# A change to a kernel

A Trainium2 kernel in Tile. Each change is traced through the code before it is run; then its result is given, and at the end why.

## The inputs

From the reference program:

~~~python
D_MODEL = 1024
BATCH = 1
SEQ = 512
DEPTH = 2
CHUNK = 64
N_MIXERS = 2
N_LAYERS_A = (DEPTH + N_MIXERS - 1) // N_MIXERS
N_LAYERS_B = DEPTH // N_MIXERS
CONV_A_WIDTH = 31
CONV_B_WIDTH = 3
N_GROUPS = 4
EXPERTS_PER_GROUP = 8
N_EXPERTS = N_GROUPS * EXPERTS_PER_GROUP
TOP_K = 2
D_EXPERT = D_MODEL // 2
ROUTE_BLOCK = 128
ALPHA = (2.0 * DEPTH) ** 0.25
BETA = (8.0 * DEPTH) ** -0.25
LN_EPS = 1e-5
kernel_name = "hybrid_conv_hmoe_deepnorm_adaln"
_drawn_inputs = setup_inputs
def setup_inputs(seed: int = 0) -> dict:
    key = jax.random.key(seed)
    ks = jax.random.split(key, 26)
    D, F = D_MODEL, D_EXPERT
    nrm = lambda k, shape, s: jax.random.normal(k, shape, jnp.float32) * s
    return {
        "x": nrm(ks[0], (BATCH, SEQ, D), 1.0),
        "c": nrm(ks[1], (BATCH, D), 1.0),
        "ada_w": nrm(ks[2], (DEPTH, D, 6 * D), 0.5 * D ** -0.5),
        "ada_b": nrm(ks[3], (DEPTH, 6 * D), 0.01),
        "a_w_in": nrm(ks[4], (N_LAYERS_A, D, 2 * D), D ** -0.5),
        "a_b_in": nrm(ks[5], (N_LAYERS_A, 2 * D), 0.01),
        "a_w_dw": nrm(ks[6], (N_LAYERS_A, CONV_A_WIDTH, D), CONV_A_WIDTH ** -0.5),
        "a_b_dw": nrm(ks[7], (N_LAYERS_A, D), 0.01),
        "a_ln_g": 1.0 + nrm(ks[8], (N_LAYERS_A, D), 0.01),
        "a_ln_b": nrm(ks[9], (N_LAYERS_A, D), 0.01),
        "a_w_out": nrm(ks[10], (N_LAYERS_A, D, D), BETA * D ** -0.5),
        "a_b_out": nrm(ks[11], (N_LAYERS_A, D), 0.01),
        "b_w_in": nrm(ks[12], (N_LAYERS_B, D, 3 * D), D ** -0.5),
        "b_w_dw": nrm(ks[13], (N_LAYERS_B, CONV_B_WIDTH, D), CONV_B_WIDTH ** -0.5),
        "b_w_out": nrm(ks[14], (N_LAYERS_B, D, D), BETA * D ** -0.5),
        "mix_ln_g": 1.0 + nrm(ks[15], (DEPTH, D), 0.01),
        "mix_ln_b": nrm(ks[16], (DEPTH, D), 0.01),
        "ffn_ln_g": 1.0 + nrm(ks[17], (DEPTH, D), 0.01),
        "ffn_ln_b": nrm(ks[18], (DEPTH, D), 0.01),
        "r_w_group": nrm(ks[19], (DEPTH, D, N_GROUPS), D ** -0.5),
        "r_b_group": nrm(ks[20], (DEPTH, N_GROUPS), 0.01),
        "r_w_expert": nrm(ks[21], (DEPTH, D, N_EXPERTS), D ** -0.5),
        "r_b_expert": nrm(ks[22], (DEPTH, N_EXPERTS), 0.01),
        "e_w_gate": nrm(ks[23], (DEPTH, N_EXPERTS, D, F), D ** -0.5),
        "e_w_up": nrm(ks[24], (DEPTH, N_EXPERTS, D, F), D ** -0.5),
        "e_w_down": nrm(ks[25], (DEPTH, N_EXPERTS, F, D), BETA * F ** -0.5),
    }
def setup_inputs(seed=0):
    import zlib
    import numpy as np
    out = dict(_drawn_inputs(seed))
    spreads = {}
    factors = {'a_b_in': 7.358,
     'a_b_dw': 4.652,
     'a_ln_g': 5.368,
     'a_ln_b': 7.573,
     'a_b_out': 3.825,
     'mix_ln_b': 2.744,
     'ffn_ln_g': 2.949,
     'ffn_ln_b': 8.099,
     'r_b_group': 4.645,
     'r_b_expert': 6.759}
    for name, (base, spread) in spreads.items():
        noise = np.random.default_rng([zlib.crc32(name.encode()), seed]).standard_normal(out[name].shape)
        drawn = base * np.exp(spread * noise) if base else spread * noise
        out[name] = __import__('jax').numpy.asarray(drawn.astype(out[name].dtype))
    for name, factor in factors.items():
        out[name] = (out[name] * factor).astype(out[name].dtype)
    return out
~~~

## The kernel

This version passes the check below. Parts that the changes do not touch are left out, as marked.

~~~python
from collections import deque
from contextlib import ExitStack
from itertools import zip_longest
import concourse.bass as bass
import concourse.tile as tile
from concourse import mybir
from concourse._compat import with_exitstack
F32 = mybir.dt.float32
F32R = mybir.dt.float32r
BF = mybir.dt.bfloat16
I32 = mybir.dt.int32
AF = mybir.ActivationFunctionType
OP = mybir.AluOpType
AX = mybir.AxisListType
ET = mybir.EngineType
D = 1024
SEQ = 512
KD = 8
NQ = 4
DEPTH = 2
NE = 32
NG = 4
CAP = 64
TAPS = 31
ALPHA = (2.0 * DEPTH) ** 0.25
EPS = 1e-5
RING = 6
NW2 = 21
LAST = 4
FREE = 2
BIG = 1e30
FAR = 4096.0
PASSES = ((2, 2), (1, 1, 1, 1), (4,), (2, 2), (3, 1), (2, 2), (3, 1), (2, 1, 1), (2, 2), (3, 1), (2, 2), (3, 1),
          (2, 2), (1, 1, 1, 1))
NP = len(PASSES)
SLOTS = [n for p in PASSES for n in p]
FIRST = [sum(len(p) for p in PASSES[:g]) for g in range(NP)]
RANKS = [-2, -1] + [0] * (NE - 2)
for _r, _p in enumerate(sorted(range(2, NE), key=lambda p: (-SLOTS[p], p))):
    RANKS[_p] = _r
STEPS = (0, 1, 1, 1, 1, 1, 1, 0)
SHIFT = ((1, 1), (1, 3), (1, 5), (0, 0))
TAPS_PE = (0, 0, 0, 0, 0, 0, 0, 10)
TAPS_G = (12, 12, 12, 12, 12, 11, 11, 6)
@with_exitstack
def trunk_kernel(ctx: ExitStack, tc: tile.TileContext, x, c, ada_w, ada_b, a_w_in, a_b_in, a_w_dw, a_b_dw,
                 a_ln_g, a_ln_b, a_w_out, a_b_out, b_w_in, b_w_dw, b_w_out, mix_ln_g, mix_ln_b, ffn_ln_g,
                 ffn_ln_b, r_w_group, r_b_group, r_w_expert, r_b_expert, e_w_gate, e_w_up, e_w_down, out,
                 dbg=None, stop=None):
    nc = tc.nc
    sb = ctx.enter_context(tc.tile_pool(name="sb", bufs=1))
    pp = ctx.enter_context(tc.tile_pool(name="pp", bufs=1, space=bass.MemoryType.PSUM))
    ctx.enter_context(tc.manual_schedule())
    V, S, G, PE = nc.vector, nc.scalar, nc.gpsimd, nc.tensor
    def T(shape, dt, tag, bufs=1):
        return sb.tile(shape, dt, name=tag, tag=tag, bufs=bufs)
    def W(shape, dt=F32):
        return sb.tile(shape, dt, name="w2", tag="w2", bufs=NW2)
    def M(shape, dt=F32):
        return sb.tile(shape, dt, name="w4", tag="w4", bufs=4)
    PB = {"a": 4, "b": 2, "c": 2}
    def P(tag, shape=(128, 512)):
        return pp.tile(list(shape), F32, name="p" + tag, tag=tag, bufs=PB[tag])
    def bc(ap, shape):
        return ap.to_broadcast(shape)
    todo, have = deque(), deque()
    state = {"out": 0}
    ids = {}
    def pump(n=RING):
        while todo and state["out"] < n:
            have.append(todo.popleft()())
            state["out"] += 1
    def unit():
        return have.popleft()
    def done(n=1):
        state["out"] -= n
        pump()
    def R(shape):
        return sb.tile(shape, F32, name="ring", tag="ring", bufs=RING)
    def u_ada(i, r, kp):
        def f():
            t = R([128, 2, 2048])
            nc.sync.dma_start(t, ada_w[i, kp * 256:(kp + 1) * 256, r * 2048:(r + 1) * 2048]
                              .rearrange("(k p) n -> p k n", p=128))
            return t
        return f
    def u_ada1(i, v, kq):
        def f():
            t = R([128, 4, D])
            w = ada_w[i, kq * 512:(kq + 1) * 512, v * D:(v + 1) * D].rearrange("(k p) n -> p k n", p=128)
            for z in (slice(0, 3), slice(3, 4)) if kq else (slice(0, 4),):
                nc.sync.dma_start(t[:, z], w[:, z])
            return t
        return f
    def u_ain(q):
        def f():
            t = R([128, KD, 2, 256])
            for h in (1, 0):
                nc.sync.dma_start(t[:, :, h, :], a_w_in[0, :, h * D + q * 256:h * D + q * 256 + 256]
                                  .rearrange("(k p) n -> p k n", p=128))
            return t
        return f
    def u_bin(nb):
        def f():
            t = R([128, 3, KD, 128])
            for z, part in enumerate((1, 2, 0)):
                nc.sync.dma_start(t[:, z], b_w_in[0, :, part * D + nb * 128:part * D + nb * 128 + 128]
                                  .rearrange("(k p) n -> p k n", p=128))
            return t
        return f
    def u_out(w, h):
        def f():
            t = R([128, 4, D])
            nc.sync.dma_start(t, w[h * 512:(h + 1) * 512, :].rearrange("(k p) n -> p k n", p=128))
            return t
        return f
    def experts(i, g):
        if g == 0:
            return [slice(0, 1), slice(1, 2)]
        if (i, g) not in ids:
            ids[i, g] = [bass.ds(nc.values_load(ids[i][:1, p:p + 1], engines=[ET.SP], min_val=0, max_val=NE - 1), 1)
                         for p in range(FIRST[g], FIRST[g] + len(PASSES[g]))]
        return ids[i, g]
    def parts_of_pass(n):
        return [(s, z, h) for h in range(2) for z in range(2) for s in range(n)] + \
               [(s, 2, u) for u in range(2) for s in range(n)]
    def u_pass(i, g, j):
        def f():
            t = R([128, 2, 2048])
            n = 2 * j + (FREE if g == 1 else 0)
            for y, (s, z, h) in enumerate(parts_of_pass(len(PASSES[g]))[n:n + 2]):
                w = (e_w_gate, e_w_up, e_w_down)[z][i, experts(i, g)[s]]
                nc.sync.dma_start(t[:, y], w.rearrange("o (p h k) n -> h p (o k n)", h=2, k=2 if z == 2 else 4)[h])
            return t
        return f
    def small_parts(i):
        res = []
        for s, z, h in parts_of_pass(len(PASSES[1]))[:FREE]:
            w = (e_w_gate, e_w_up, e_w_down)[z][i, experts(i, 1)[s]].rearrange("o (p h k) n -> h p (o k) n", h=2, k=4)[h]
            res.append([W([128, 512]) for _ in range(4)])
            for k in range(4):
                nc.sync.dma_start(res[-1][k], w[:, k, :])
        return res
    def u_last(i, d):
        def f():
            n = len(PASSES[-1])
            t = R([128, n, 2, 512])
            for s, e in enumerate(experts(i, NP - 1)):
                nc.sync.dma_start(t[:, s], e_w_down[i, e].rearrange("o (p h k) n -> h p (o k) n", h=2, k=2)
                                  [1][:, :, d * 512:(d + 1) * 512])
            return t
        return f
    def q_ada(i, r):
        return [u_ada(i, r, kp) for kp in range(4)]
    todo += [u_ada1(0, 1, 0), u_ada1(0, 1, 1), u_ain(0), u_ada1(0, 0, 0), u_ada1(0, 0, 1)]
    rest = deque(q_ada(0, 1) + [u_ada1(0, v, kq) for v in (4, 5) for kq in range(2)])
    for nb, n in enumerate(STEPS):
        todo += [u_ain(nb // 2)] if nb and nb % 2 == 0 else []
        todo += [rest.popleft() for _ in range(n)]
    for i in range(DEPTH):
        if i == 1:
            todo += [u_bin(nb) for nb in range(2)]
            for nb in range(2, KD):
                todo += [u_ada1(1, 1 + nb // 2, nb % 2), u_bin(nb)]
        else:
            todo += [rest.popleft()]
        todo += [u_out((a_w_out, b_w_out)[i][0], h) for h in range(2)]
        todo += list(rest) if i == 0 else []
        todo += [u_ada1(1, v, kq) for v in ((1, 0), (5,))[i] for kq in range(2)]
        for g in range(NP):
            n = len(PASSES[g])
            if g < NP - 1:
                todo += [u_pass(i, g, j) for j in range(3 * n - (FREE // 2 if g == 1 else 0))]
            else:
                todo += [u_pass(i, g, j) for j in range(5 * n // 2)] + [u_last(i, d) for d in range(2)]
    rows = [W([128, 128]) for _ in range(5)]
    RC = {}
    def prow(E, t, r, ap):
        n = ap.shape[0]
        E.dma_start(rows[t][r:r + n, :], ap)
        return r + n
    r = prow(nc.sync, 0, 0, c.rearrange("o (r p) -> (o r) p", p=128))
    prow(nc.sync, 0, r, ada_b.rearrange("l (r p) -> (l r) p", p=128))
    X = T([128, NQ, D], F32, "X")
    nc.sync.dma_start(X, x[0].rearrange("(q p) d -> p q d", p=128))
    pump(1)
    r = 0
    for name, ap in (("b_in", a_b_in), ("b_dw", a_b_dw), ("ln_g", a_ln_g), ("ln_b", a_ln_b), ("b_out", a_b_out),
                     ("mg", mix_ln_g), ("mb", mix_ln_b), ("fg", ffn_ln_g), ("fb", ffn_ln_b)):
        RC[name] = r
        r = prow(nc.sync, 1, r, ap.rearrange("l (r p) -> (l r) p", p=128))
        if name == "b_out":
            pump(2)
    n1 = r
    prow(nc.sync, 2, 0, a_w_dw[0, :16].rearrange("k (r p) -> (k r) p", p=128))
    prow(nc.sync, 3, 0, a_w_dw[0, 16:].rearrange("k (r p) -> (k r) p", p=128))
    prow(nc.sync, 4, 0, b_w_dw[0].rearrange("k (r p) -> (k r) p", p=128))
    pump()
    def half(q, h):
        return X[:, q, h * 512:(h + 1) * 512]
    def load_router(i):
        t = W([128, KD, NG + NE])
        S.dma_start(t[:, :, :NG], r_w_group[i].rearrange("(k p) n -> p k n", p=128))
        S.dma_start(t[:, :, NG:], r_w_expert[i].rearrange("(k p) n -> p k n", p=128))
        return t
    def fold_router(i, rw, aff, off):
        p = P("b")
        for k in range(KD):
            PE.matmul(p[:, :NG + NE], bc(off[:, k:k + 1], [128, 128]), rw[:, k, :], start=k == 0, stop=k == KD - 1)
        def finish():
            V.tensor_add(rb[:, i, :], rb[:, i, :], p[:, :NG + NE])
            V.tensor_mul(rw, rw, bc(aff[:, :, None], [128, KD, NG + NE]))
        return finish
    def by_rows(aff, off):
        p = P("b")
        t = W([8, 256])
        for z, a in enumerate((aff, off)):
            PE.transpose(p[:8, z * 128:(z + 1) * 128], a, ident)
        S.activation(t.rearrange("k (a z j) -> k z a j", z=2, j=8),
                     p[:8, :256].rearrange("k (z a j) -> k z a j", z=2, j=8), AF.Copy)
        r = T([128, 2, 8], F32, "aff8")
        for k in range(KD):
            nc.sync.dma_start(r[16 * k:16 * k + 16].rearrange("p z j -> p (z j)"),
                              t[k:k + 1, :].rearrange("o (a y) -> o a y", y=16))
        return r[:, 0], r[:, 1]
    IOTA = dict(allow_small_or_imprecise_dtypes=True)
    jp = W([128, 128], I32)
    G.iota(jp, pattern=[[1, 128]], base=0, channel_multiplier=-1)
    ident = T([128, 128], F32, "ident")
    V.tensor_scalar(ident, jp, 0.0, None, op0=OP.is_equal)
    before = T([128, 128], BF, "before")
    V.tensor_scalar(before, jp, 0.0, None, op0=OP.is_gt)
    ones_b = T([128, 128], BF, "ones_b")
    V.memset(ones_b, 1.0)
    mw = W([128, 128])
    V.memset(mw, 1.0 / D)
    ones = T([128, 32], F32, "ones")
    V.memset(ones, 1.0)
    few = T([128, 6], F32, "few")
    epst, warm, shb = few[:, 0:1], few[:, 1:2], few[:, 2:6]
    V.memset(epst, EPS)
    U = T([128, KD * SEQ], F32, "RC")
    ut = [U[:, (nb % 4) * 544:(nb % 4) * 544 + TAPS - 1 + SEQ] for nb in range(KD)]
    for nb in range(4):
        G.memset(ut[nb][:, :TAPS - 1], 0.0)
    slot = T([128, 128], F32, "slot")
    G.iota(slot, pattern=[[1, 128]], base=0, channel_multiplier=0, **IOTA)
    rev = T([128, NE], F32, "rev")
    G.iota(rev, pattern=[[-1, NE]], base=NE, channel_multiplier=0, **IOTA)
    lim = T([1, 8], F32, "lim")
    G.iota(lim, pattern=[[CAP, 8]], base=0, channel_multiplier=0, **IOTA)
    ecol = T([NE, 4], F32, "ecol")
    G.iota(ecol[:, 0:1], pattern=[[0, 1]], base=0, channel_multiplier=1, **IOTA)
    V.tensor_scalar(ecol[:, 1:2], ecol[:, 0:1], -1.0, float(NE), op0=OP.mult, op1=OP.add)
    V.tensor_scalar(ecol[:, 2:3], ecol[:, 0:1], 2.0, None, op0=OP.is_ge)
    V.tensor_scalar(ecol[:, 3:4], ecol[:, 0:1], 2.0, 0.0, op0=OP.subtract, op1=OP.min)
    rank = T([NE, NE], BF, "rank")
    cap = T([1, NE], BF, "cap")
    for p in range(NE):
        G.memset(rank[:, p:p + 1], float(RANKS[p]))
        G.memset(cap[:, p:p + 1], 32.0 * SLOTS[p])
    side = {}
    for kind in set(PASSES):
        if len(kind) > 1:
            t = side[kind] = T([128, len(kind)], F32, "side%d" % (len(side),))
            V.memset(t, 0.0)
            o = 0
            for s, n in enumerate(kind):
                for _ in range(n):
                    V.memset(t[o:o + 32, s:s + 1], 1.0)
                    o += 32
    rb = T([128, DEPTH, NG + NE], F32, "rb")
    for i in range(DEPTH):
        G.dma_start(rb[:, i, :NG], bc(r_b_group[i:i + 1, :], [128, NG]))
        G.dma_start(rb[:, i, NG:], bc(r_b_expert[i:i + 1, :], [128, NE]))
    colA = T([128, 104], F32, "colA")
    colP = T([128, n1], F32, "colP")
    dwc = W([128, TAPS * 8])
    dwb = T([128, 24], F32, "dwb")
    def columns(t, n, dst):
        p = P("b")
        PE.transpose(p[:, :n], rows[t][:n, :], ident[:n, :n])
        S.activation(dst, p[:, :n], AF.Copy)
    def pcol(name, j, n=1):
        return colP[:, RC[name] + j:RC[name] + j + n]
# ... lines 286 to 292 left out
        def __init__(self, i, v, tag, n=2):
            self.i, self.v, self.n, self.tag, self.k, self.p = i, v, n, tag, 0, None
# ... lines 295 to 307 left out
        def copy(self):
            self.s = W([128, 256 * self.n])
            S.activation(self.s, self.p, AF.Copy)
            return self
# ... lines 312 to 325 left out
        def __init__(self, i, v, tag, room):
            super().__init__(i, v, tag, 1)
            self.acc, self.s = room[:2], room[2][:, :256]
        def step(self):
            w = unit()
            for kk in range(4):
                for h in range(2):
                    src, a = w[:, kk, h * 512:(h + 1) * 512], self.acc[h]
                    if self.k == 0:
                        V.tensor_scalar(a, src, cact[:, :1], None, op0=OP.mult)
                    else:
                        V.scalar_tensor_tensor(a, src, cact[:, self.k:self.k + 1], a, op0=OP.mult, op1=OP.add)
                self.k += 1
            done()
            return self
        def copy(self):
            self.p = P(self.tag, (128, 256))
            for j in range(4):
                PE.matmul(self.p[32 * j:32 * j + 32, :], ones, self.acc[j // 2][:, j % 2 * 256:j % 2 * 256 + 256],
                          start=True, stop=True)
            S.activation(self.s, self.p, AF.Copy)
            return self
    class AdaP(AdaV):
        def __init__(self, i, v, tag, room):
            super().__init__(i, v, tag, room)
            self.z, self.w, self.at = room[3:], None, 0
        def step(self, n):
            for j in range(self.at, min(16, self.at + n)):
                if j % 8 == 0:
                    self.w = unit()
                src, a = self.w[:, j % 8 // 2, j % 2 * 512:j % 2 * 512 + 512], self.acc[j % 2]
                z = a if j < 2 else self.z[j % len(self.z)]
                S.activation(z, src, AF.Copy, scale=cact[:, j // 2:j // 2 + 1])
                if j >= 2:
# ... lines 360 to 363 left out
    def mod(i, v):
        return mods[i][:, v * 8:v * 8 + 8]
    def affine(g, b, sc, sh):
        a = T([128, KD], F32, "affA", 2)
        o = T([128, KD], F32, "affB", 2)
        V.tensor_mul(a, g, sc)
        V.tensor_mul(o, b, sc)
        V.tensor_add(o, o, sh)
        return a, o
    def row(cols, scale=1.0, tag="b"):
        res = []
        for h in range(2):
            p = P(tag)
            for b in range(4):
                PE.transpose(p[:, b * 128:(b + 1) * 128], bc(cols[:, h * 4 + b:h * 4 + b + 1], [128, 128]), ident)
            res.append(W([128, 512]))
            S.activation(res[h], p, AF.Copy, scale=scale)
        return res
    def split(hi, lo, x, E=None):
        S.activation(hi, x, AF.Copy)
        (E or V).tensor_sub(lo, x, hi.bitcast(F32))
    def mm3(p, ah, al, bh, bl, start, stop):
        PE.matmul(p, ah, bh, start=start, stop=False)
        PE.matmul(p, ah, bl, start=False, stop=False)
        PE.matmul(p, al, bh, start=False, stop=stop)
    def spread(halves, then=None, between=None):
        st = T([128, 2, 6], F32, "bst", 2)
        for h in range(2):
            V.bn_stats(st[:, h, :], halves[h])
            if between and not h:
                between()
        mv = T([128, 4], F32, "mv", 2)
        V.bn_aggr(mv[:, 0:2], st)
        if then:
            then()
        S.activation(mv[:, 2:3], mv[:, 1:2], AF.Sqrt, bias=epst, scale=1.0)
        return mv
    def invert(mv):
        V.reciprocal(mv[:, 2:3], mv[:, 2:3])
        V.tensor_scalar(mv[:, 3:4], mv[:, 0:1], mv[:, 2:3], -1.0, op0=OP.mult, op1=OP.mult)
    def ln(q, then=None):
        mv = spread([half(q, 0), half(q, 1)], then)
        invert(mv)
        for h in range(2):
            if h:
                V.tensor_scalar(half(q, h), half(q, h), mv[:, 2:3], mv[:, 3:4], op0=OP.mult, op1=OP.add)
            else:
                S.activation(half(q, h), half(q, h), AF.Identity, bias=mv[:, 3:4], scale=mv[:, 2:3])
    def to_channels(q, a, o):
        res = []
        for h in range(2):
            p = P("c", (128, 4, 128))
# ... lines 416 to 419 left out
            for b in range(4):
# ... lines 421 to 423 left out
                else:
                    V.tensor_scalar(t[:, b, :], p[:, b, :], a[:, k:k + 1], o[:, k:k + 1], op0=OP.mult, op1=OP.add)
            res.append(t)
        return res
    def scale_rows(q, a, o):
        for h in range(2):
            G.tensor_mul(half(q, h), half(q, h), a[h])
            G.tensor_add(half(q, h), half(q, h), o[h])
    class Out:
        def __init__(self, grow, inner):
            self.w, self.grow, self.ws, self.u, self.ready = [unit(), unit()], grow, {}, {}, -1
            self.inner = inner
        def fold(self, k):
            self.ws[k] = []
            for h in range(2):
                z = self.w[k // 4][:, k % 4, h * 512:(h + 1) * 512]
                if self.inner:
                    G.tensor_mul(z, z, self.grow[h])
                hi = W([128, 512], F32R)
                S.activation(hi, z, AF.Copy)
                self.ws[k].append((hi, W([128, 512], F32R), z))
        def low(self, k):
            self.ready = k
            for hi, lo, z in self.ws[k]:
                V.tensor_sub(lo, z, hi.bitcast(F32))
            if k % 4 == 3:
                done()
        def early(self, k, u):
            t = W([128, 512], F32R), W([128, 512], F32R)
            split(*t, u)
            self.u[k] = t
        def run(self, uT, pre, uh, ul, extra, turn, copies, logits, choose, fill, hook):
            def u(k):
                if k not in self.u:
                    pre(k)
                    S.activation(uh[:, k, :], uT[k // 2][:, k % 2, :], AF.Copy)
            def u_low(k):
                if k not in self.u:
                    V.tensor_sub(ul[:, k, :], uT[k // 2][:, k % 2, :], uh[:, k, :].bitcast(F32))
                    self.u[k] = uh[:, k, :], ul[:, k, :]
            def prod(k, q, halves=(0, 1)):
                qs = slice(q * 128, (q + 1) * 128)
                ukh, ukl = self.u[k]
                for h in halves:
                    mm3(acc[q, h], ukh[:, qs], ukl[:, qs], *self.ws[k][h][:2], start=k == 0, stop=k == KD - 1)
            last = range(KD - LAST, KD)
            u(0)
# ... lines 471 to 513 left out
                def then():
                    if q >= 2:
                        copies(q - 2)
                        hook("high", q - 1)
# ... lines 518 to 553 left out
    def columns_of_taps():
        for t, n, dst in ((1, n1, colP), (2, 128, dwc[:, :128]), (3, 120, dwc[:, 128:]), (4, 24, dwb)):
            columns(t, n, dst)
    class Shift:
        def spread(self):
            self.c = W([128, KD, 32])
            V.tensor_copy(self.c, bc(mod(0, 0)[:, :, None], [128, KD, 32]))
        def step(self, w):
            p = P("b", (128, 128))
            for k in range(KD):
                for j in range(4):
                    z = slice(j % 2 * 128, j % 2 * 128 + 128)
                    PE.matmul(p[32 * j:32 * j + 32, :], self.c[:, k, :], w[:, k, j // 2, z],
                              start=k == 0, stop=k == KD - 1)
            self.s = W([128, 128])
            S.activation(self.s, p, AF.Copy)
        def finish(self):
            q = P("b", (128, 128))
            PE.transpose(q, self.s, ident)
            V.tensor_add(shb.rearrange("p (h e) -> p h e", h=2),
                         q.rearrange("p (h e r) -> p h e r", h=2, r=32)[:, :, :, 0],
                         pcol("b_in", 0, 16).rearrange("p (h e) -> p h e", h=2)[:, :, :2])
    uT = [M([128, 2, SEQ]) for _ in range(4)]
    vt = [uT[k // 2][:, k % 2, :] for k in range(KD)]
    def conv(nb):
        u = ut[nb]
        def src(j):
            return u[:, j:j + SEQ], dwc[:, j * 8 + nb:j * 8 + nb + 1]
# ... lines 582 to 594 left out
        t = W([128, 512])
        for n, j in enumerate(range(ng + ne, TAPS)):
            a, wj = src(j)
            if n == 1 and nb >= 2:
                V.scalar_tensor_tensor(acc[n], a, wj, m0, op0=OP.mult, op1=OP.subtract)
            elif n < 2:
# ... lines 601 to 608 left out
    def build_diag(nb):
        diag[nb] = [W([128, 4, 128]) for _ in range(0, TAPS_PE[nb], 4)]
        for j in range(TAPS_PE[nb]):
            t = TAPS_G[nb] + j
            S.activation(diag[nb][j // 4][:, j % 4, :], ident, AF.Copy, scale=dwc[:, t * 8 + nb:t * 8 + nb + 1])
    def moments(k):
        sq = W([128, 512])
        S.activation(sq, vt[k], AF.Square)
        for z, src in enumerate((vt[k], sq)):
            for q in range(NQ):
                PE.matmul(pm[32 * q:32 * q + 32, z, :], mw[:, 32 * q:32 * q + 32], src[:, q * 128:(q + 1) * 128],
                          start=k == 0 and z == 0, stop=k == KD - 1 and z == 1)
    def gate(nb):
        pg, pa = pga[nb]
        b = shb if nb < 2 else pcol("b_in", 0, 16)
        sg = W([128, 512])
        S.activation(sg, pg, AF.Sigmoid, bias=b[:, 2 + nb:3 + nb] if nb < 2 else b[:, 8 + nb:9 + nb], scale=1.0)
        V.scalar_tensor_tensor(ut[nb][:, TAPS - 1:], pa, b[:, nb:nb + 1], sg, op0=OP.add, op1=OP.mult)
# ... lines 627 to 714 left out
    maps = by_rows(aff, off)
    res = Out(grow, False)
    room = R([128, 8, 512])
    side_ada = AdaP(1, 1, "c", [room[:, n] for n in range(6)])
    res.fold(0)
    rsb = [P("a") for _ in range(2)]
    for z in range(2):
# ... lines 722 to 724 left out
    def add_bias(q):
        for h in range(2):
            G.tensor_add(half(q, h), half(q, h), gb[h])
    def conv_norm(k):
        V.tensor_mul(vt[k], vt[k], rsb[0])
        V.tensor_add(vt[k], vt[k], rsb[1])
        S.activation(vt[k], vt[k], AF.Silu, bias=pcol("ln_b", k), scale=pcol("ln_g", k))
        if k == 0:
            for z in range(2):
                t = W([128, 512])
                if z:
                    V.tensor_copy(t, rsb[z])
                else:
                    S.activation(t, rsb[z], AF.Copy)
                rsb[z] = t
    pre = conv_norm
    for i in range(DEPTH):
        small = W([128, 512])
        def part(o, *shape):
            n = 1
            for d in shape:
                n *= d
            t = small[:, o:o + n]
            return t if len(shape) == 1 else t.rearrange("p (a b) -> p a b", a=shape[0])
        go, ge = part(144, NQ, NG), part(160, NQ, NG)
        m1, m2, w1, kk = [part(176 + 16 * n, NQ, NG) for n in range(4)]
        gm, gw, kg = [part(240 + 4 * n, NQ) for n in range(3)]
        O = T([128, NQ, NE], BF, "r_O")
# ... lines 753 to 756 left out
        def turn(q):
            hr[q] = [P("b", (128, 4, 128)) for _ in range(2)]
            for k in range(KD):
                PE.transpose(hr[q][k // 4][:, k % 4, :], X[:, q, k * 128:(k + 1) * 128], ident)
        def copies(q):
            for h in range(2):
                t = W([128, 4, 128])
                if h and q == NQ - 1:
                    V.tensor_copy(t, hr[q][h])
                else:
                    S.activation(t, hr[q][h], AF.Copy)
                hr[q][h] = t
        def logits(q):
            p = P("a")
            for k in range(KD):
                PE.matmul(p[:, :3 * (NG + NE)].rearrange("p (r n) -> p r n", r=3), hr[q][k // 4][:, k % 4, :],
                          bc(rw[:, k, None, :], [128, 3, NG + NE]), start=k == 0, stop=k == KD - 1)
            V.tensor_add(Lg[:, q, :], p[:, :NG], rb[:, i, :NG])
            V.tensor_add(Ew[:, q, :], p[:, NG:NG + NE], rb[:, i, NG:])
# ... lines 776 to 779 left out
        def first_max(dst, m, src, kk):
            sh = list(src.shape)
            V.tensor_reduce(m, src, axis=AX.X, op=OP.max)
            yield
            V.tensor_tensor(dst, src, bc(m[:, :, None], sh), op=OP.is_equal)
            yield
            V.tensor_mul(dst, dst, bc(rev[:, None, NE - sh[2]:], sh))
            yield
            V.tensor_reduce(kk, dst, axis=AX.X, op=OP.max)
            yield
            V.tensor_tensor(dst, dst, bc(kk[:, :, None], sh), op=OP.is_equal)
        def choose():
            for _ in zip_longest(first_max(e1, Fl(m1), El, Fl(kk)), first_max(go, gm, Lg, kg)):
                pass
            V.scalar_tensor_tensor(Ew, o1, -BIG, Ew, op0=OP.mult, op1=OP.add)
            for _ in first_max(e2, Fl(m2), El, Fl(kk)):
                pass
            V.tensor_add(O, o1, o2)
            V.tensor_mul(by_group(O), by_group(O), bc(go[:, :, :, None], [128, NQ, NG, NE // NG]))
        def by_group(t):
            return t.rearrange("p q (g e) -> p q g e", g=NG)
        def hook(what, q):
            qs = slice(q * 128, (q + 1) * 128)
            hi, lo, x = nh[:, :, qs], nl[:, :, qs], X[:, q, :].rearrange("p (n k) -> p k n", k=KD)
            if what == "high":
                S.activation(hi, x, AF.Copy)
            else:
                V.tensor_sub(lo, x, hi.bitcast(F32))
        res.run(uT, pre, nh, nl, None if i else add_bias, turn, copies, logits, choose, flex, hook)
        cnt = P("b")
        for q in range(NQ):
# ... lines 811 to 820 left out
        VW = W([128, 2, NQ, NE])
        V.scalar_tensor_tensor(VW[:, 0], pos[:, :, :NE], FAR, O, op0=OP.add, op1=OP.mult)
        V.tensor_scalar(VW[:, 0], VW[:, 0], -FAR, None, op0=OP.add)
        def hits(dst, e):
            V.tensor_tensor(dst, bc(slot[:, None, :dst.shape[2]], dst.shape), bc(e[:, :, None], dst.shape),
                            op=OP.is_equal)
        def onehot(t, g, at):
            o = s = 0
            while s < len(PASSES[g]):
                n = PASSES[g].count(PASSES[g][s])
                c = 32 * PASSES[g][s]
                e = FIRST[g] + s
                sh = [128, t.shape[1], n, c]
                V.tensor_tensor(t[:, :, o:o + n * c].rearrange("p q (n c) -> p q n c", c=c),
                                bc(slot[:, None, None, :c], sh), bc(at[:, :, e:e + n, None], sh), op=OP.is_equal)
                s += n
                o += n * c
        def pair(Q, at, passes=(0, 1), t=None):
            t = t or [W([128, 2, 256], F32R) for _ in range(2)]
            for h in range(2):
                for j in passes:
                    onehot(t[h][:, :, j * 128:j * 128 + 128], 2 * Q + j, at[:, 2 * h:2 * h + 2])
            return t
        def oh(Q, q, j=None):
            r = ohs[Q][q // 2][:, q % 2, :]
            return r if j is None else r[:, j * 128:j * 128 + 128]
        def xe(Q, k, j=None):
            r = xes[Q][k // 4][:, k % 4, :]
            return r if j is None else r[:, j * 128:j * 128 + 128]
        def gather(Q, k0, n=2):
            if k0 == 0:
                xes.append([M([128, 4, 256]) for _ in range(2)])
            ps = [P("c", (128, 2, 256)) for _ in range(n // 2)]
            for part, src in enumerate((nh, nl)):
                for k in range(k0, k0 + n):
                    for q in range(NQ):
                        PE.matmul(ps[(k - k0) // 2][:, k % 2], src[:, k, q * 128:(q + 1) * 128], oh(Q, q),
                                  start=q == 0 and part == 0 and k % 2 == 0, stop=q == NQ - 1 and part == 1 and k % 2 == 1)
            affe, offe = maps
            for p in ps:
                k = k0
                S.activation(xe(Q, k), p[:, 0], AF.Identity, bias=offe[:, k:k + 1], scale=affe[:, k:k + 1])
                k = k0 + 1
                V.tensor_scalar(xe(Q, k), p[:, 1], affe[:, k:k + 1], offe[:, k:k + 1], op0=OP.mult, op1=OP.add)
                k0 += 2
# ... lines 866 to 879 left out
        def by_expert(z):
            p = P("a")
            for q in range(NQ):
                PE.transpose(p[:NE, q * 128:(q + 1) * 128], VW[:, z, q, :], ident)
            t = W([NE, 512])
            S.activation(t, p[:NE, :], AF.Copy)
            return t
        def by_place(t, tag):
            p = P("a", (128, NQ, 128))
            for q in range(NQ):
                PE.matmul(p[:, q, :NE], t[:, q * 128:(q + 1) * 128], perm, start=True, stop=True)
            d = T([128, NQ, NE], F32, tag)
            V.tensor_copy(d, p[:, :, :NE])
            return d
# ... lines 894 to 936 left out
        def counts():
            V.tensor_tensor(nbf[:, 0], bc(lim[:, None, :], [1, NE, 8]), bc(cap[:, :, None], [1, NE, 8]), op=OP.add)
            V.tensor_tensor(nbf[:, 1], bc(pid[:1, NE:2 * NE, None], [1, NE, 8]), nbf[:, 0], op=OP.is_gt)
            nbs = W([1, NE + 1])
            V.tensor_reduce(nbs[:, :NE], nbf[:, 1], axis=AX.X, op=OP.add)
            V.tensor_reduce(nbs[:, NE:], nbs[:, :NE], axis=AX.X, op=OP.max)
            V.tensor_copy(nbi, nbs)
        def slots_of(ohq, e, kind, C=None):
            n = len(kind)
            p = P("c")
            for q in range(NQ):
                PE.matmul(p[:, :4 * n], ohq(q), Wd[:, q, 4 * e:4 * e + 4 * n], start=q == 0, stop=q == NQ - 1)
            w = T([128, 10], F32, "ws", 4)
            if n == 1:
                V.tensor_reduce(w[:, 8:9], p[:, :2], axis=AX.X, op=OP.add)
            else:
                V.scalar_tensor_tensor(w[:, :2 * n].rearrange("p (n z) -> p n z", z=2),
                                       p[:, :4 * n].rearrange("p (n z) -> p n z", z=4)[:, :, :2], 1.0,
                                       bc(side[kind][:, :, None], [128, n, 2]), op0=OP.mult, op1=OP.mult,
                                       accum_out=w[:, 8:9])
            V.tensor_copy(w[:, 9:10], p[:, 2:3])
            if C is None:
                C = W([128, 512], F32R)
            for q in range(NQ):
                V.tensor_scalar(C[:, q * 128:(q + 1) * 128], slot, 128.0 * q, w[:, 9:10], op0=OP.add, op1=OP.is_equal)
            return w[:, 8:9], C
        def add_out(q, d, p):
            V.tensor_add(half(q, d), half(q, d), p)
        def combine(pend, j):
            if pend is not None:
                C, ys = pend
                q, d = divmod(j, 2)
                p = P("b")
                for z in range(2):
                    PE.matmul(p, C[:, q * 128:(q + 1) * 128], ys[d][z], start=z == 0, stop=z == 1)
                add_out(q, d, p)
        def block(e, rest, eid, tiles):
            (C, yh, yl, oh), (xa, xb), ox, wt = tiles
            t = oh.rearrange("p (q c) -> p q c", q=NQ)
            for s in range(2):
                hits(t[:, :, s * CAP:(s + 1) * CAP], rest)
            w, _ = slots_of(lambda q: t[:, q, :], e, (4,), C)
            for h, xt in enumerate((xa, xb)):
                p = P("c")
                for q in range(NQ):
                    for z, src in enumerate((nh, nl)):
                        PE.matmul(p.rearrange("p (k n) -> p k n", n=128), t[:, q, :],
                                  src[:, 4 * h:4 * h + 4, q * 128:(q + 1) * 128], start=q == 0 and z == 0,
                                  stop=q == NQ - 1 and z == 1)
                S.activation(xt, p, AF.Copy)
                p = P("c", (128, 4, 128))
                for b in range(4):
                    PE.transpose(p[:, b, :], xt[:, b * 128:(b + 1) * 128], ident)
                affe, offe = maps
                for b in range(4):
                    k = h * 4 + b
                    S.activation(ox[h][:, b], p[:, b, :], AF.Identity, bias=offe[:, k:k + 1], scale=affe[:, k:k + 1])
            p = P("c")
            for k in range(KD):
                for z, src in enumerate((e_w_gate, e_w_up)):
                    S.dma_start(wt[:, z, :], src[i, eid].rearrange("o (p k) n -> k p (o n)", k=KD)[k])
                for f in range(2):
                    PE.matmul(p[f * 64:f * 64 + 64, :], ox[k // 4][:, k % 4, :CAP], wt[:, :, f * 256:(f + 1) * 256],
                              start=k == 0, stop=k == KD - 1)
            S.activation(xa[:, :256], p[:, :256], AF.Silu)
            V.tensor_mul(xa[:, :256], xa[:, :256], p[:, 256:])
            p = P("c")
            for b in range(2):
                PE.transpose(p[:, b * 128:(b + 1) * 128], xa[:, b * 128:(b + 1) * 128], ident)
            V.tensor_copy(xb[:, :256], p[:, :256])
            p = P("c")
            for f in range(4):
                o = f % 2 * 128 + f // 2 * 64
                S.dma_start(wt.rearrange("p a b -> p (a b)"),
                            e_w_down[i, eid, f * 128:(f + 1) * 128, :].rearrange("o p n -> p (o n)"))
                for d in range(2):
                    PE.matmul(p[d * 64:d * 64 + 64, :], xb[:, o:o + 64], wt[:, d, :], start=f == 0, stop=f == 3)
            for d in range(2):
                z = slice(d * 64, d * 64 + 64)
                V.scalar_tensor_tensor(xa[z], p[z], w[z], GF[d][z], op0=OP.mult, op1=OP.mult)
            split(yh, yl, xa)
            for q in range(NQ):
                for d in range(2):
                    p = P("b")
                    z = slice(d * 64, d * 64 + 64)
                    for j in range(2):
                        PE.matmul(p, C[z, q * 128:(q + 1) * 128], (yh, yl)[j][z], start=j == 0, stop=j == 1)
                    add_out(q, d, p)
        def blocks(j):
            return nc.values_load(nbi[:1, j:j + 1], min_val=0, max_val=SEQ // CAP)
        def beyond():
            most = blocks(NE)
            with tc.If(most > 0):
                tiles = ([W([128, 512], F32R) for _ in range(4)], [W([128, 512]) for _ in range(2)],
                         [W([128, 4, 128]) for _ in range(2)], M([128, 2, 512]))
                for e in range(NE):
                    n = blocks(e)
                    with tc.If(n > 0):
                        eid = bass.ds(nc.values_load(ids[i][:1, e:e + 1], engines=[ET.Activation], min_val=0,
                                                     max_val=NE - 1), 1)
                        V.tensor_scalar(rest, Vd[:, :, e], float(CAP - 32 * SLOTS[e]), None, op0=OP.add)
                        with tc.For_i(0, n):
                            V.tensor_scalar(rest, rest, -float(CAP), None, op0=OP.add)
                            block(e, rest, eid, tiles)
        sums = {}
        def residual(q, tag):
            sums[q] = [P(tag), P(tag)]
            for d in range(2):
                PE.matmul(sums[q][d], ident, half(q, d), start=True, stop=False)
        pend = None
        ahead_parts = small_parts(i)
        for g, kind in enumerate(PASSES):
            Q, j = g // 2, g % 2
            ns = len(kind)
            wide = kind[0] if len(set(kind)) == 1 else 1
            cols, o = [], 0
            for s, n in enumerate(kind):
                for _ in range(n // wide):
                    cols.append((s, 32 * o, 32 * (o + wide)))
                    o += wide
            ohq = lambda q: oh(Q, q, j)
            if g == NP - 1:
                beyond()
            tiles, free = [], 0
            def piece(y):
                if g == 1:
                    y -= FREE
                    if y < 0:
                        return ahead_parts[y + FREE]
                while len(tiles) <= y // 2:
                    tiles.append(unit())
                return tiles[y // 2][:, y % 2].rearrange("p (k n) -> p k n", k=4)
            def release(y):
                nonlocal free
                if g == 1:
                    y -= FREE
                while 2 * free + 2 <= y:
                    done()
                    free += 1
            pgu = [P("a"), P("a")]
            for t in range(2 * KD):
                z, k = t // 4 % 2, t // 8 * 4 + t % 4
                if t % 4 == 0:
                    w = [piece(t // 4 * ns + s) for s in range(ns)]
                for s, a, b in cols:
                    PE.matmul(pgu[z][a:b, :], xe(Q, k, j)[:, a:b],
                              w[s][t % 4] if isinstance(w[s], list) else w[s][:, t % 4, :], start=k == 0,
                              stop=k == KD - 1)
                if t % 4 == 3:
                    release((t // 4 + 1) * ns)
                if g == 1:
                    if t == 1:
                        arow, brow = row(pcol("mg", i * 8, 8), ALPHA), row(pcol("mb", i * 8, 8), ALPHA)
                        for q in range(NQ):
                            scale_rows(q, arow, brow)
                    if t in (3, 6):
                        gather(1, 0 if t == 3 else 2)
                    for item in {7: (0,), 9: (1, 2), 11: (3, 4), 13: (5, 6)}.get(t, ()):
                        combine(pend, item)
                elif t in (4, 8, 12):
                    combine(pend, t // 2 - 2)
                    combine(pend, t // 2 - 1)
                if g == 0:
                    if t in (1, 4):
                        gather(0, {1: 4, 4: 6}[t])
                    elif t == 6:
                        weigh()
                    elif t == 11:
                        counts()
                        ohs.append(pair(1, Vd))
                if i == 0 and g == NP - 1 and t == 1:
                    nxt_aff = affine(pcol("fg", 0, 8), pcol("fb", 0, 8), mod(1, 1), mod(1, 0))
                if i == DEPTH - 1 and g == NP - 1 and t == 13:
                    arow, brow = row(pcol("fg", i * 8, 8)), row(pcol("fb", i * 8, 8))
                if t == 12 and g:
                    ws, C = slots_of(ohq, FIRST[g], kind)
            hid = W([128, 512])
            S.activation(hid, pgu[0], AF.Silu)
            if g == NP - 1:
                S.activation(warm, epst, AF.Sqrt)
            V.tensor_mul(hid, hid, pgu[1])
            if g > 1:
                combine(pend, 6)
            combine(pend, 7)
            def ahead(n):
                if 0 < Q < NP // 2 - 1:
                    gather(Q + 1, 4 * j + 2 * n)
                elif g == 1:
                    gather(1, 4 + 2 * n)
            if g == 0:
                GF = row(mod(i, 5))
                t = by_expert(1)
            ahead(0)
            pt = P("b")
            for b in range(4):
                PE.transpose(pt[:, b * 128:(b + 1) * 128], hid.rearrange("p (n f) -> p f n", f=4)[:, b], ident)
            hT = W([128, 512])
            V.tensor_copy(hT, pt)
            if g == 0:
                Wd = places(t)
            ahead(1)
            pd = [P("a"), P("a")]
            for u in range(2):
                last = g == NP - 1 and u == 1
                if last:
                    w = [unit(), unit()]
                    w = [[w[d][:, s] for d in range(2)] for s in range(ns)]
                else:
                    w = [piece((4 + u) * ns + s) for s in range(ns)]
                    w = [[v.rearrange("p (f d) n -> p f d n", d=2)[:, :, d] for d in range(2)] for v in w]
                for x in range(4):
                    f, d = (x % 2, x // 2) if last else (x // 2, x % 2)
                    for s, a, b in cols:
                        PE.matmul(pd[d][a:b, :], hT[:, (2 * u + f) * 128 + a:(2 * u + f) * 128 + b], w[s][d][:, f, :],
                                  start=u + f == 0, stop=u + f == 2)
                    if g == NP - 1 and x % 2 and 2 * u + x // 2 < 2 + i:
                        residual(2 * u + x // 2, ("ba", "bca")[i][2 * u + x // 2])
                if last:
                    done(2)
                else:
                    release((5 + u) * ns)
            if g == 0:
                ws, C = slots_of(ohq, FIRST[g], kind)
            ys = [W([128, 512]) for _ in range(2)]
            for d in range(2):
                V.scalar_tensor_tensor(ys[d], pd[d], ws, GF[d], op0=OP.mult, op1=OP.mult)
            for d in range(2):
                y = W([128, 512], F32R), W([128, 512], F32R)
                split(*y, ys[d])
                ys[d] = y
            pend = (C, ys)
            if j == 1 and Q + 2 < NP // 2:
                ohs.append(pair(Q + 2, Vd))
        if dbg is not None and stop == f"moe{i}":
            for j in range(8):
                combine(pend, j)
            nc.sync.dma_start(dbg.rearrange("(q p) d -> p q d", p=128), X)
            return
        C, ys = pend
        mvs = {}
        def total(q):
            for d in range(2):
                for z in range(2):
                    PE.matmul(sums[q][d], C[:, q * 128:(q + 1) * 128], ys[d][z], start=False, stop=z == 1)
        if i == DEPTH - 1:
            for n in range(NQ + 1):
                if n < NQ:
                    total(n)
                    if n == 2:
                        residual(3, "a")
                    mvs[n] = spread(sums[n])
                if n == 0:
                    continue
                q, mv = n - 1, mvs[n - 1]
                invert(mv)
                for h in range(2):
                    t = half(q, h)
                    if h == 0 or q == NQ - 1:
                        V.scalar_tensor_tensor(t, sums[q][h], mv[:, 0:1], arow[h], op0=OP.subtract, op1=OP.mult)
                        V.scalar_tensor_tensor(t, t, mv[:, 2:3], brow[h], op0=OP.mult, op1=OP.add)
                    else:
                        S.activation(t, sums[q][h], AF.Identity, bias=mv[:, 3:4], scale=mv[:, 2:3])
                        G.tensor_mul(t, t, arow[h])
                        G.tensor_add(t, t, brow[h])
                    nc.sync.dma_start(out[0, q * 128:(q + 1) * 128, h * 512:(h + 1) * 512], t)
            break
        aff, off = nxt_aff
        hh = T([128, KD, SEQ], F32R, "RB")
        hl = T([128, KD, SEQ], F32R, "RC")
        uT = [M([128, 2, SEQ]) for _ in range(4)]
        def channels(q):
            ch[q] = to_channels(q, aff, off)
        def parts_of(q):
            qs = slice(q * 128, (q + 1) * 128)
            for h, t in enumerate(ch[q]):
                split(hh[:, 4 * h:4 * h + 4, qs], hl[:, 4 * h:4 * h + 4, qs], t, G)
        def weights(w, parts, E=None):
            res = []
            for z, h in parts:
                s = W([128, 4, 128], F32R), W([128, 4, 128], F32R)
                split(*s, w[:, z, 4 * h:4 * h + 4, :], E)
                res.append(s)
            return res
        def products(z, qs):
            for k in range(KD):
                wh, wl = ws[2 * z + k // 4]
                mm3(pw[z][:, qs], wh[:, k % 4, :], wl[:, k % 4, :], hh[:, k, qs], hl[:, k, qs], start=k == 0,
                    stop=k == KD - 1)
        parts = [(z, h) for z in range(3) for h in range(2)]
        ch, pw, ws = {}, [], []
        w = unit()
        def normalize(q):
            mv = mvs[q]
            invert(mv)
            for h in range(2):
                S.activation(half(q, h), sums[q][h], AF.Identity, bias=mv[:, 3:4], scale=mv[:, 2:3])
        def plain(z, q):
            if z == len(pw):
                pw.append(P("a"))
            for k in range(KD):
                PE.matmul(pw[z][:, q * 128:(q + 1) * 128], w[:, z, k, :], ch[q][k // 4][:, k % 4, :], start=k == 0,
                          stop=k == KD - 1)
# ... lines 1239 to 1272 left out
        for nb in range(KD):
            if nb:
                ws = nxt
                pw = [P("a") for _ in range(3)]
                for z in range(3):
                    products(z, slice(0, 512))
                    if nb > 1 and nb % 2 and z < 2:
                        if z:
                            rnd.finish()
# ... lines 1282 to 1304 left out
            if nb == KD - 1:
                aff, off = affine(pcol("mg", 8, 8), pcol("mb", 8, 8), mod(1, 4), mod(1, 3))
                fold_router(1, rw, aff, off)()
                maps = by_rows(aff, off)
                res = Out(grow, True)
                for k in range(2):
                    res.fold(k)
                    res.low(k)
                    res.early(k, uT[0][:, k, :])
            sg = W([128, 512])
            S.activation(sg, pw[0], AF.Copy)
# ... lines 1316 to 1324 left out
_INS = ['x', 'c', 'ada_w', 'ada_b', 'a_w_in', 'a_b_in', 'a_w_dw', 'a_b_dw', 'a_ln_g', 'a_ln_b', 'a_w_out', 'a_b_out',
        'b_w_in', 'b_w_dw', 'b_w_out', 'mix_ln_g', 'mix_ln_b', 'ffn_ln_g', 'ffn_ln_b', 'r_w_group', 'r_b_group',
        'r_w_expert', 'r_b_expert', 'e_w_gate', 'e_w_up', 'e_w_down']
_OUTS = [((1, 512, 1024), 'float32')]
def kernel(**inputs):
# ... lines 1330 to 1336 left out
    for name in _INS:
        a = _np.ascontiguousarray(inputs[name])
        arrays[f"in_{name}_dram"] = a
        args.append(nc.dram_tensor(f"in_{name}_dram", a.shape, _mybir.dt.from_np(a.dtype), kind="ExternalInput").ap())
    for i, (shape, dtype) in enumerate(_OUTS):
        dt = _mybir.dt.from_np(_np.dtype(dtype))
        args.append(nc.dram_tensor(f"out_{i}_dram", shape, dt, kind="ExternalOutput").ap())
    with _tile.TileContext(nc) as tc:
        trunk_kernel(tc, *args)
    r = _run(nc, [arrays], core_ids=[0])
    got = tuple(r.results[0][f"out_{i}_dram"] for i in range(len(_OUTS)))
    return got[0]
~~~

## The check

Each version is built for the chip and then run in the instruction-level simulator with its race detector on. The run must end, and the outputs must be finite and agree with the reference within bounds. A version can fail by a data race, a semaphore race, a deadlock, NaN or inf, wrong values, a read of memory that it has not written, or a refusal by the build. The simulator fills memory that was never written with NaN and refuses most reads of bytes that still belong to an earlier tile. Tile gives a tile its slot at its first write; tiles of one tag take their slots in the order in which the code first writes them, while other ready work may be reordered; a deadlock over slots is found when the kernel is built.

## Change 1, to the kernel above

~~~diff
--- before.py
+++ after.py
@@ -27,7 +27,6 @@
 RING = 6
 NW2 = 21
 LAST = 4
-FREE = 2
 BIG = 1e30
 FAR = 4096.0
 PASSES = ((2, 2), (1, 1, 1, 1), (4,), (2, 2), (3, 1), (2, 2), (3, 1), (2, 1, 1), (2, 2), (3, 1), (2, 2), (3, 1),
@@ -127,20 +126,11 @@
     def u_pass(i, g, j):
         def f():
             t = R([128, 2, 2048])
-            n = 2 * j + (FREE if g == 1 else 0)
-            for y, (s, z, h) in enumerate(parts_of_pass(len(PASSES[g]))[n:n + 2]):
+            for y, (s, z, h) in enumerate(parts_of_pass(len(PASSES[g]))[2 * j:2 * j + 2]):
                 w = (e_w_gate, e_w_up, e_w_down)[z][i, experts(i, g)[s]]
                 nc.sync.dma_start(t[:, y], w.rearrange("o (p h k) n -> h p (o k n)", h=2, k=2 if z == 2 else 4)[h])
             return t
         return f
-    def small_parts(i):
-        res = []
-        for s, z, h in parts_of_pass(len(PASSES[1]))[:FREE]:
-            w = (e_w_gate, e_w_up, e_w_down)[z][i, experts(i, 1)[s]].rearrange("o (p h k) n -> h p (o k) n", h=2, k=4)[h]
-            res.append([W([128, 512]) for _ in range(4)])
-            for k in range(4):
-                nc.sync.dma_start(res[-1][k], w[:, k, :])
-        return res
     def u_last(i, d):
         def f():
             n = len(PASSES[-1])
@@ -170,7 +160,7 @@
         for g in range(NP):
             n = len(PASSES[g])
             if g < NP - 1:
-                todo += [u_pass(i, g, j) for j in range(3 * n - (FREE // 2 if g == 1 else 0))]
+                todo += [u_pass(i, g, j) for j in range(3 * n)]
             else:
                 todo += [u_pass(i, g, j) for j in range(5 * n // 2)] + [u_last(i, d) for d in range(2)]
     rows = [W([128, 128]) for _ in range(5)]
@@ -1044,7 +1034,6 @@
             for d in range(2):
                 PE.matmul(sums[q][d], ident, half(q, d), start=True, stop=False)
         pend = None
-        ahead_parts = small_parts(i)
         for g, kind in enumerate(PASSES):
             Q, j = g // 2, g % 2
             ns = len(kind)
@@ -1055,21 +1044,13 @@
                     cols.append((s, 32 * o, 32 * (o + wide)))
                     o += wide
             ohq = lambda q: oh(Q, q, j)
-            if g == NP - 1:
-                beyond()
             tiles, free = [], 0
             def piece(y):
-                if g == 1:
-                    y -= FREE
-                    if y < 0:
-                        return ahead_parts[y + FREE]
                 while len(tiles) <= y // 2:
                     tiles.append(unit())
                 return tiles[y // 2][:, y % 2].rearrange("p (k n) -> p k n", k=4)
             def release(y):
                 nonlocal free
-                if g == 1:
-                    y -= FREE
                 while 2 * free + 2 <= y:
                     done()
                     free += 1
@@ -1080,7 +1061,7 @@
                     w = [piece(t // 4 * ns + s) for s in range(ns)]
                 for s, a, b in cols:
                     PE.matmul(pgu[z][a:b, :], xe(Q, k, j)[:, a:b],
-                              w[s][t % 4] if isinstance(w[s], list) else w[s][:, t % 4, :], start=k == 0,
+                              w[s][:, t % 4, :], start=k == 0,
                               stop=k == KD - 1)
                 if t % 4 == 3:
                     release((t // 4 + 1) * ns)
@@ -1108,7 +1089,7 @@
                     nxt_aff = affine(pcol("fg", 0, 8), pcol("fb", 0, 8), mod(1, 1), mod(1, 0))
                 if i == DEPTH - 1 and g == NP - 1 and t == 13:
                     arow, brow = row(pcol("fg", i * 8, 8)), row(pcol("fb", i * 8, 8))
-                if t == 12 and g:
+                if t == 12 and 0 < g < NP - 1:
                     ws, C = slots_of(ohq, FIRST[g], kind)
             hid = W([128, 512])
             S.activation(hid, pgu[0], AF.Silu)
@@ -1118,6 +1099,9 @@
             if g > 1:
                 combine(pend, 6)
             combine(pend, 7)
+            if g == NP - 1:
+                beyond()
+                ws, C = slots_of(ohq, FIRST[g], kind)
             def ahead(n):
                 if 0 < Q < NP // 2 - 1:
                     gather(Q + 1, 4 * j + 2 * n)
~~~

### Trace

1. The hunks, in order.
- `FREE = 2` is removed; its four uses go in the hunks below.
- `u_pass`: pass 1 takes parts `[2 * j:2 * j + 2]` like every other pass; tag `ring`, shape [128, 2, 2048].
- `small_parts` is removed: eight `w2` tiles [128, 512] and eight sync DMAs per layer.
- `todo`: pass 1 queues `3 * n` = 12 units instead of 11.
- `ahead_parts = small_parts(i)` is removed.
- `beyond()` leaves the top of pass 13; `piece` and `release` lose the offset for g == 1.
- The gate/up matmul always reads `w[s][:, t % 4, :]`; PSUM tag `a`.
- `slots_of` at t == 12 is skipped for g == 13; tags `c`, `ws`, `w2`.
- `beyond()` and `slots_of` follow `combine(pend, 7)` in pass 13; tags `w2`, `w4`, `b`, `c`, `ws`, and the tiles `rest` and X.

2. Does a printed line still name `FREE`, `small_parts` or `ahead_parts`? The uses in `u_pass`, `todo`, `piece` and `release` all go. Parts of `conv`, `finish`, `kernel`, `places`, `run`, `step`, `to_channels` and `weigh` are left out and are not guessed at.

3. Are producer and consumer of the ring in step for pass 1? With n = 4, `parts_of_pass` gives 16 gate/up parts and 8 down parts, 24 in all, 12 units of 2.
- t = 0: `piece(0..3)` pops units 0, 1 (parts s = 0..3, z = 0, h = 0). At t = 3 `release(4)` calls `done()` twice, free = 2.
- t = 4: pieces 4..7, z = 1, h = 0, units 2, 3; the loop has z = 4 // 4 % 2 = 1, k = 0.
- t = 8: pieces 8..11, z = 0, h = 1, k = 4. t = 12: pieces 12..15; `release(16)` leaves free = 8.
- Down: u = 0 pieces 16..19, `release(20)`, free = 10; u = 1 pieces 20..23, units 10, 11, `release(24)`, free = 12.
Twelve queued, twelve popped, twelve released. The old count was 22 parts in 11 units plus 2 small parts, which agrees with `3 * n - 1`. The rearrange `(o k n)` with k = 4 gives 2048 columns, and `piece` splits them as `p (k n) -> p k n`, k = 4, the same row k of half h that `small_parts` loaded. The list branch has no remaining caller.

4. Can `values_load(ids[i]...)` be traced before `ids[i]` exists? Pass 0 uses static `slice(0, 1), slice(1, 2)` and has 3 × 2 = 6 units, equal to `RING`. The first unit of pass 1 is the seventh after the start of pass 0, so `pump` builds it only at the first `done()` inside pass 0: t = 3, `release(2)`. The passing code called `experts(i, 1)` earlier, in `small_parts(i)` just before the loop, so `ids[i]` is set before the loop. The load now comes later than before and after the write in trace order.

5. Can the sync queue block in a cycle? The first pass-1 DMA needs the slot of pass-0 unit 0, read by the matmuls at t = 0..3, and the register from `ids[i]`, written before the loop. Neither depends on a later sync DMA. Each later unit takes the slot freed by the `done()` that pumped it, whose readers are already traced.

6. What does `beyond()` in its new place read? `nbi` from `counts()` (g = 0, t = 11), `Vd`, `Wd`, `GF` (g = 0), `nh`, `nl`, `maps`, `rest`, `ids[i]`. All are written before pass 13 begins. It adds into X through `add_out`. Its order against the other users of X: all eight `combine(pend, ·)` of pass 12 now come first (t = 4, 8, 12 give items 0..5, then 6, 7), and `residual` reads `half(q, d)` later, in the `pd` loop. Additions into X only change their order, which is rounding. `GF` is not rebound; `arow, brow` at t == 13 are new tiles for the final norm.

7. Are there `w2` slots for the block? `beyond` first-writes 4 + 2 + 2 = 8 `W` tiles. Tiles written earlier and read later, counted from printed lines:
- Old place: `small`, if it is still live (holds `rest` or router parts; the definition is left out), `GF` 2, `pend` = C plus 4 `ys` halves = 5. Total 8 plus unknowns, then 8 more.
- New place: `small`, if it is still live, `GF` 2, `hid` 1, and in layer 1 `arow`, `brow` 4. `pend` is dead after `combine(pend, 7)`. `ohs[6]` (2 tiles, read by `slots_of`) is live in both places, and C of pass 13 is not yet allocated because `slots_of` moved behind the block.
Layer 0 holds 4 against 8; layer 1 holds 8 against 8. With `ohs`, 10 + 8 = 18 ≤ `NW2` = 21. Demand is no larger than in the place that built.

8. `w4` (bufs 4): `xes[6]` is gathered at g = 10, 11, since `0 < Q < 6`. Its 2 tiles are last read by the matmuls at t = 15 of pass 13. The `M([128, 2, 512])` of the block therefore meets fewer live tiles than at the top of the pass.

9. PSUM. Tag `c` (2 slots): with `slots_of` skipped at t == 12, the previous `c` tiles are those of passes 11 and 12, read by then. The block's `P("c")` tiles are each read before the next but one. Tag `b` (2): `row` at t == 13 and the `combine` tiles are drained by `S.activation` and `add_out`. Tag `a`: `pgu[0]` is read by the Silu, `pgu[1]` by `V.tensor_mul(hid, hid, pgu[1])`, both before the block. No accumulation group is open across the `If`: `pgu` stops at k = 7, and `residual` opens `sums` only afterwards. A `start=True` in the block cannot clear bits that a later add needs.

10. The `ws` tag (bufs 4). The block's `slots_of` allocates `w` inside the loop; pass 13's own `ws` is allocated after the block and read by `V.scalar_tensor_tensor(ys[d], pd[d], ws, GF[d], ...)`. It is written before that read, and no outside `ws` tile is live over the block, since pass 12's was consumed at the end of pass 12. `ohq` still points to `oh(6, q, 1)`, `FIRST[13]` and `kind` are unchanged, so C and `ws` are the same values. The moved `P("c")` is drained by the `V` reads in `slots_of` before `residual(1, "c")` of layer 1 takes two `c` slots.

11. Neighbours. On ScalarE the block follows `S.activation(warm, epst, AF.Sqrt)` and uses Silu; the Trainium skill's page "ScalarE: Activation LUTs" says the compiler puts a table load before each activation that needs one, so only time is affected. On TensorE the moved matmuls precede the transposes of `hid` into `pt`, another bank. The ring at the block: 10 units plus 2 `u_last`; `release(16)` has freed 8, units 8, 9 and both `u_last` tiles are pumped and are read after the block, which uses no ring tile. The removed DMAs filled only their own eight tiles.

12. Weighing. The unit count for pass 1 closes at 12 on both sides, the id load is later than in the passing version, and no pool is asked for more than before. The riskiest new access is the eight `W` first-writes inside `tc.If(most > 0)` while `hid`, `arow` and `brow` stay live; it is closed by `combine(pend, 7)` standing before `beyond()` and `slots_of` standing after it. The remaining doubt lies in live tiles from lines left out. The version is expected to pass.

Verdict before the run: it passes the check (chance of passing: 82 in 100).

### Result

The version passed the check. It also gave the right result on a Trainium2 chip.

## Why change 1 passed

A near version deadlocked:

~~~text
DeadlockException: Deadlock detected!
Tile ws_5319 (needed by I-5263, BassTileConditionalBlock from kernel.py::1019) is waiting for a slot of tag 'ws' (without tag= or offset=, a tile's tag is its name) of pool 'sb' (bufs=4); only 1 of that tag's slots is held (by ws_5209), but this control-flow block can't start until as many are free as its body uses.
If the tiles on a line above must be live at the same time, raise bufs= for their tag or give some of them another tag.
  line 1327, in kernel: with _tile.TileContext(nc) as tc:
~~~

From that version to this one:

~~~diff
--- before.py
+++ after.py
@@ -1090,5 +1090,5 @@
                 if i == DEPTH - 1 and g == NP - 1 and t == 13:
                     arow, brow = row(pcol("fg", i * 8, 8)), row(pcol("fb", i * 8, 8))
-                if t == 12 and g:
+                if t == 12 and 0 < g < NP - 1:
                     ws, C = slots_of(ohq, FIRST[g], kind)
             hid = W([128, 512])
@@ -1102,4 +1102,5 @@
             if g == NP - 1:
                 beyond()
+                ws, C = slots_of(ohq, FIRST[g], kind)
             def ahead(n):
                 if 0 < Q < NP // 2 - 1:
~~~

The tightest place is tag `ws`, `T([128, 10], F32, "ws", 4)` in `slots_of`, once `beyond()` stands in the middle of pass 13. The deciding rule comes from the near version's message: where its body uses no tile of the tag from outside, a control-flow block cannot start until as many slots of the tag are free as its body uses, up to the tag's `bufs`. The body of `tc.If(most > 0)` calls `block`, and so `slots_of`, once for each of the 32 experts. Three free slots were refused, so it needs all 4.

The near version kept `if t == 12 and g:`. Pass 13's `ws`, likely `ws_5209`, was then written before the block and last read after it, by `V.scalar_tensor_tensor(ys[d], pd[d], ws, GF[d], ...)`. The block waited for that slot, and the slot's reader stood behind the block.

This version excludes pass 13 with `0 < g < NP - 1` and calls `ws, C = slots_of(ohq, FIRST[g], kind)` after `beyond()`, so no `ws` tile is live across the block. The earlier kernel had the same `t == 12 and g` line, protected by `beyond()` standing at the top of pass 13: after pass 12's `ws` was consumed and before pass 13's was written. The chip run confirms the values for these inputs.

The trace in hindsight. The forecast was right. Step 10 decided it: "no outside `ws` tile is live over the block". It did not state the message's rule, and step 12 ranked the `W` tiles above `ws`.

Step 1, "its four uses": `FREE` is used six times, in five places (`u_pass`, `small_parts`, `todo`, `piece` twice, `release`). Step 8, "2 tiles are last read by the matmuls at t = 15": the tile for k = 0..3 is last read at t = 7; t = 15 holds for the second.

Steps 4 and 6 rested in part on left-out lines (`ids[i]`, `rest`). Step 6, "All are written before pass 13 begins", does not hold for `rest`: its printed writes lie inside `beyond()`. Step 7, "the definition is left out": `small = W([128, 512])` is printed; what is missing is the definition of the tile `rest`. The pass settles the doubt over unseen live `w2` tiles.

To carry over. When a `tc.If` or `tc.For_i` block is moved, list every tag its body allocates and count the outside tiles of that tag written before the block and read after it. Where the body uses no tile of the tag from outside, the free slots must cover what the body uses, up to the tag's `bufs`, and here one held `ws` slot of 4 was too many.
